# A change to a kernel

A Trainium2 kernel in raw Bass. Each change is traced through the code before it is run; then its result is given, and at the end why.

## The inputs

From the reference program:

~~~python
D_MODEL = 1024
BATCH = 1
SEQ = 256
DEPTH = 2
DEC_BATCH = 8
DEC_SEQ = 4
PAST_LEN = 1024
PAGE_SIZE = 128
HEAD_DIM = 64
MIX_W = D_MODEL
CONV_CH = MIX_W // 4
CONV_WIDTH = 31
ATTN_GROUPS = ((128, 1), (512, 4), (2048, 16))
HEADS_PER_GROUP = (MIX_W - CONV_CH) // 2 // HEAD_DIM // len(ATTN_GROUPS)
ATTN_HEADS = HEADS_PER_GROUP * len(ATTN_GROUPS)
ATTN_W = ATTN_HEADS * HEAD_DIM
ATTN_SCALE = HEAD_DIM ** -0.5
RWKV_HEADS = (MIX_W - CONV_CH - ATTN_W) // HEAD_DIM
RWKV_W = RWKV_HEADS * HEAD_DIM
LORA_DECAY = 64
LORA_AAA = 64
LORA_GATE = 128
LNX_EPS = 64e-5
ROPE_THETA = 10000.0
MEM_TOKENS = 256
XATTN_HEADS = 4
XATTN_HEAD_DIM = D_MODEL // XATTN_HEADS
D_FF = 2816
NORM_EPS = 1e-6
A_COLS = 2 * CONV_CH
B_COLS = 3 * ATTN_W
C_COLS = 3 * RWKV_W + LORA_DECAY + LORA_AAA + LORA_GATE
IN_COLS = A_COLS + B_COLS + C_COLS
F32 = jnp.float32
kernel_name = 'hymba_conv_dilated_rwkv7_macaron_step'
~~~

The reference program's inputs, by name, type and shape:

~~~text
x_prompt: float32 [1, 256, 1024]
x_sample: float32 [8, 4, 1024]
cache_conv: float32 [2, 8, 30, 256]
cache_win1_k: float32 [2, 8, 128, 2, 64]
cache_win1_v: float32 [2, 8, 128, 2, 64]
cache_win2_k: float32 [2, 8, 512, 2, 64]
cache_win2_v: float32 [2, 8, 512, 2, 64]
cache_win3_k: float32 [2, 8, 1024, 2, 64]
cache_win3_v: float32 [2, 8, 1024, 2, 64]
state_shift: float32 [2, 8, 1408]
state_wkv: float32 [2, 8, 6, 64, 64]
cache_mem_k: float32 [2, 8, 256, 4, 256]
cache_mem_v: float32 [2, 8, 256, 4, 256]
mem_prompt: float32 [1, 256, 1024]
ffn1_norm: float32 [2, 1024]
ffn1_w_gate: float32 [2, 1024, 2816]
ffn1_w_up: float32 [2, 1024, 2816]
ffn1_w_down: float32 [2, 2816, 1024]
mix_norm: float32 [2, 1024]
w_in: float32 [2, 1024, 3072]
w_out: float32 [2, 1024, 1024]
conv_w: float32 [2, 31, 256]
conv_b: float32 [2, 256]
conv_ln_g: float32 [2, 256]
conv_ln_b: float32 [2, 256]
rwkv_shift_mix: float32 [2, 1408]
rwkv_w0: float32 [2, 384]
rwkv_w_up: float32 [2, 64, 384]
rwkv_a0: float32 [2, 384]
rwkv_a_up: float32 [2, 64, 384]
rwkv_g_up: float32 [2, 128, 384]
rwkv_k_k: float32 [2, 384]
rwkv_k_a: float32 [2, 384]
rwkv_r_k: float32 [2, 6, 64]
rwkv_lnx_g: float32 [2, 384]
rwkv_lnx_b: float32 [2, 384]
xattn_norm: float32 [2, 1024]
mem_norm: float32 [2, 1024]
xattn_w_q: float32 [2, 1024, 1024]
xattn_w_kv: float32 [2, 1024, 2048]
xattn_w_o: float32 [2, 1024, 1024]
ffn2_norm: float32 [2, 1024]
ffn2_w_gate: float32 [2, 1024, 2816]
ffn2_w_up: float32 [2, 1024, 2816]
ffn2_w_down: float32 [2, 2816, 1024]
final_norm: float32 [1024]
~~~

## The kernel

This version passes the check below. Parts that the changes do not touch are left out, as marked.

~~~python
from contextlib import ExitStack
import numpy as np
import concourse.bass as bass
from concourse import mybir
F32 = mybir.dt.float32
F32R = mybir.dt.float32r
ALU = mybir.AluOpType
ACT = mybir.ActivationFunctionType
AX_X = mybir.AxisListType.X
P = 128
DEPTH, D_MODEL, D_FF = 2, 1024, 2816
TP, DEC_BATCH, DEC_SEQ = 256, 8, 4
TS = DEC_BATCH * DEC_SEQ
T = TP + TS
PAST_LEN = 1024
MEM = 256
KT = D_MODEL // P
FT = D_FF // P
HD = 64
TAPS = 31
HIST = TAPS - 1
GROUPS = ((128, 1), (512, 4), (2048, 16))
G = len(GROUPS)
CACHED = tuple(min(w, PAST_LEN) for w, _ in GROUPS)
# ... lines 25 to 28 left out
J = 3
LEVELS = (2, 4, 8, 16, 32)
HC = 2 * J * HD
CHUNKS = 7 * 32 + 8
# ... lines 33 to 39 stand in the diff
IN_SEQ = (10, 11, 12, 13, 14, 15, *range(10), *range(16, IN_TILES))
SLAB = 2048
NSLOT = 4
MEMK_EARLY = 6
K_EARLY = 4
EARLY = KT // 2
PRESUM = {"ffn1": EARLY, "mix": EARLY, "xattn": KT - 1, "ffn2": KT - 1}
EARLY_UNITS = 2
STAGES = (("ffn1", 33), ("in", 12), ("wink", 4), ("winv", 4), ("out", 4), ("q", 4), ("kv", 8),
          ("memk", 8), ("memv", 8), ("o", 4), ("ffn2", 33))
UNIT = SLAB // 2
NW = 3
CACHES = ("wink", "winv", "memk", "memv")
ORDER = [(_name, _i) for _name, _n in STAGES for _i in range(_n)]
for _i, _next in ((0, ("wink", 0)), (1, ("winv", 1))):
    ORDER.remove(("out", _i))
    ORDER.insert(ORDER.index(_next), ("out", _i))
_first = ORDER.index(("in", 0))
ORDER[_first:_first + IN_TILES // 2] = [("in", _t // 2) for _t in IN_SEQ[::2]]
# ... lines 59 to 66 left out
UNITS, NUNIT, UNIT_OF_SLAB = {}, 0, {}
# ... lines 68 to 74 left out
SLAB_OF_UNIT = {u + half: (n, half) for n, u in UNIT_OF_SLAB.items() for half in range(2)}
# ... lines 76 to 80 left out
ARENA = 23910
NSTORE = 9
PAR, NPAR = {}, 0
# ... lines 84 to 89 left out
CON, NCON = {}, 0
# ... lines 91 to 95 left out
def constants():
# ... lines 97 to 108 left out
    half = HD // 2
# ... lines 110 to 156 left out
    def done(self, ins, name=None):
        if ins is not self.last:
            self.n += 1
            ins.then_inc(self.sem, 1)
            self.last = ins
        if name is not None and self.recording:
            assert self.at.setdefault(name, self.n) == self.n, name
        return ins
# ... lines 165 to 173 left out
    def value(self, l, name):
        return l * self.total + (self.total + (self.known.get(name, 1) if self.known else 1))
# ... lines 176 to 179 left out
def program(nc, x_in, mem_in, stream, small, consts, conv_hist, wkv_in, copies, outs, known=None):
    (y_out, conv_out, kv_out, shift_out, wkv_p_out, wkv_s_out, memk_out, memv_out) = outs
    known = known or {}
    with ExitStack() as ctx:
# ... lines 184 to 187 left out
        banks8 = ctx.enter_context(nc.psum_tensor("bank", [P, 8, 512], F32))
        bank = [banks8[:, i, :] for i in range(8)]
# ... lines 190 to 196 left out
        h_lo, h_hi = split_at("h_lo", [P, KT, T], h_at), split_at("h_hi", [P, KT, T], h_at + KT * T * 4)
        w_hi = ctx.enter_context(nc.sbuf_tensor("w_hi", [P, NW, UNIT], F32R))
        w_lo = ctx.enter_context(nc.sbuf_tensor("w_lo", [P, NW, UNIT], F32R))
        par_all = sb("par_all", [P, DEPTH, NPAR])
        con = sb("con", [P, NCON])
        rs = sb("rs", [P, T])
        halves = sb("halves", [P, 2 * J])[:]
        keep_own = sb("keep_own", [P, NC_TILES])[:]
# ... lines 205 to 209 left out
        arena = sb("arena", [P, ARENA])
# ... lines 211 to 213 left out
        ident, ones, heads = c("ident", P), c("ones", P), c("heads", P)
        top = [0]
# ... lines 216 to 225 left out
        def over(name, view_start, *dims):
            return split_at(name, [P, *dims], arena_at + view_start * 4)
# ... lines 228 to 236 left out
        top[0] = KT * T
# ... lines 238 to 255 left out
        pz_own = pz.rearrange("p k (b c) -> p k b c", b=DEC_BATCH)[:, :, :, 0:P] \
            .rearrange("p k b (h c) -> p k h b c", h=4)[:, :, :, :, 0:DEC_SEQ]
        top[0] = 0
        xs = take(NC_TILES, T)
        qkv = take(3 * G, T)
        up = take(2, HIST + TP)
        us = take(2, DEC_BATCH * (HIST + DEC_SEQ))
        a_start = top[0]
        a_p, b_p, k_p, r_p = (take(J, T) for _ in range(4))
        gz, oT = (take(J, T) for _ in range(2))
        bon = h_free[:, 0:J, :]
# ... lines 267 to 269 left out
        mids = take(J, 2)
        shift_o = take(NC_TILES, 1 + DEC_BATCH)
        base2 = top[0]
# ... lines 273 to 280 stand in the diff
        top[0] = base2
        blocks0 = [take(HC) for _ in range(6)]
        xfull = [take(2 * J, P) for _ in range(2)]
# ... lines 284 to 286 left out
        blocks1 = [xs[:, 0:8, :].rearrange("p c t -> p (c t)")[:, i * HC:(i + 1) * HC] for i in range(6)]
# ... lines 288 to 291 left out
        top[0] = base2
        usel = take(DEC_BATCH, J * P)
        vsel_parts = []
        for at, n in ((a_start + 2 * 4 * CHUNKS, 4), (ARENA - 2 * 2 * T, 3), (base2 + 18 * J * P - J * P, 1)):
            vsel_parts.append(arena[:, at:at + n * J * P].rearrange("p (b c) -> p b c", b=n))
# ... lines 297 to 306 left out
        top[0] = base2
# ... lines 308 to 322 left out
        us4 = us.rearrange("p a (b t) -> p a b t", b=DEC_BATCH)
        f_p = f[:, :, 0:1 + TP]
        f_s = f[:, :, 1 + TP:].rearrange("p c (b t) -> p c b t", b=DEC_BATCH)
# ... lines 326 to 328 left out
        def bt(ap):
            return ap.rearrange("p (b t) -> p b t", t=DEC_SEQ)
        tensor_done, vector_done, scalar_done = sem("tensor_done"), sem("vector_done"), sem("scalar_done")
# ... lines 332 to 341 left out
        TL, VL, SL, PL = (Line(s, known.get(n)) for s, n in ((tensor_done, "t"), (vector_done, "v"), (scalar_done, "s"),
                                                             (pool_done, "p")))
# ... lines 344 to 347 left out
        def _(sp):
            sp.dma_start(x[:], x_in).then_inc(start_landed, 16)
            first = CON["turn"]
            sp.dma_start(con[:, 0:first], consts[:, 0:first]).then_inc(start_landed, 16)
            gains = PAR["conv_w"]
            sp.dma_start(par_all[:, :, 0:gains], small[:, :, 0:gains]).then_inc(par_landed, 16)
            flat = stream.rearrange("l n p c -> (l n) p c")
            for l in range(DEPTH):
                for n in range(NSLAB):
# ... lines 357 to 363 left out
                    if l == 0 and n == NSLOT + 4:
                        sp.dma_start(con[:, first:], consts[:, first:]).then_inc(con_landed, 16)
                        sp.dma_start(par_all[:, :, gains:], small[:, :, gains:]).then_inc(con_landed, 16)
                    if n % 5 == 4 and n // 5 < len(copies):
                        src, dst = copies[n // 5]
                        sp.dma_start(dst[l], src[l]).then_inc(copied, 16)
            sp.wait_ge(copied, 16 * 6 * DEPTH)
        @block.gpsimd
        def _(pool):
            n_stores = [0]
            def store(dst, src, name):
                pool.dma_start(dst, src).then_inc(stored, 16)
                n_stores[0] += 1
                stores[name] = n_stores[0]
            def presum(l, tag, n):
                for k in range(1, n):
# ... lines 380 to 382 left out
                    PL.done(nc.gpsimd.tensor_tensor(sq[:, 0, :], sq[:, 0, :], sq[:, k, :], ALU.add), (tag, "added", k))
            pool.sem_inc(pool_done, PL.tail)
            PL.begin_prologue()
            presum(-1, "next", EARLY)
            pool.wait_ge(con_landed, 32)
            for l in range(DEPTH):
                n_stores[0] = 0
                PL.begin_layer()
                presum(l, "mix", EARLY)
                pool.wait_ge(vector_done, VL.value(l, ("ffn1", "x", KT - 1)))
                pool.wait_ge(tensor_done, TL.value(l, ("ffn1", "down", 1)))
                pool.dma_start(us4[:, :, :, 0:HIST], conv_hist[l]).then_inc(layer_landed, 16)
                pool.wait_ge(vector_done, VL.value(l, ("glu", 1)))
                par = par_all[:, l, :]
                def products(tap):
                    for ch in range(2):
                        w = par[:, PAR["conv_w"] + ch * TAPS + tap:PAR["conv_w"] + ch * TAPS + tap + 1]
                        bias = par[:, PAR["conv_b"] + ch:PAR["conv_b"] + ch + 1]
                        out = (prod[:, tap % 2, ch, :] if tap else ycv[:, ch, :])[:, 0:TP]
                        if tap:
                            p_ = nc.gpsimd.tensor_scalar(out, up[:, ch, tap:tap + TP], w, None, ALU.mult)
                        else:
                            p_ = nc.gpsimd.tensor_scalar(out, up[:, ch, tap:tap + TP], w, bias, ALU.mult, ALU.add)
# ... lines 406 to 409 left out
                for tap in range(1, TAPS):
                    if tap + 1 < TAPS:
# ... lines 412 to 428 left out
                pool.wait_ge(scalar_done, SL.value(l, ("in", IN_TILES - 1)))
# ... lines 430 to 450 left out
        def raw_unit(u):
            n, half = SLAB_OF_UNIT[u]
            return slots[:, n % NSLOT, half * UNIT:(half + 1) * UNIT]
        def next_unit(u):
            if EXTRA - NW <= u <= EXTRA:
                return u + NW + 1 if u < EXTRA else None
            return u + NW if all(not u < end <= u + NW for end in RUN_ENDS) else None
# ... lines 458 to 480 left out
        def _(pe):
# ... lines 482 to 485 left out
            for l in range(DEPTH):
                TL.begin_layer()
                def claim(b, released_by):
                    if free[b] is not None:
                        pe.wait_ge(*free[b])
                    free[b] = reached(l, *released_by)
# ... lines 492 to 494 left out
                def split(u, k):
                    pe.wait_ge(vector_done, VL.value(l, ("lo", u)) if u >= EARLY_UNITS else VL.value(l - 1, ("next", "lo", u)))
                    return tuple(w.rearrange("p (k c) -> p k c", k=k) for w in w_halves(l, u))
                def mm3(out, lhs, rhs, start, stop):
                    mm(out, lhs[0], rhs[0], start=start, stop=False)
                    mm(out, lhs[0], rhs[1], start=False, stop=False)
                    return mm(out, lhs[1], rhs[0], start=False, stop=stop)
                def sum_squares(tag, n=T, squares=sq):
                    first = PRESUM.get(tag, 1)
                    claim(7, (SL, (tag, "rms")))
                    if first > 1:
                        l_, tag_ = next_or_own(l, tag, first - 1)
                        pe.wait_ge(pool_done, PL.value(l_, (tag_, "added", first - 1)))
                    for k in (0, *range(first, KT)):
                        l_, tag_ = next_or_own(l, tag, k)
                        pe.wait_ge(scalar_done, SL.value(l_, (tag_, "sq", k)))
                        i = mm(bank[7][:, 0:n], ones, squares[:, k, 0:n], start=k == 0, stop=k == KT - 1)
                    TL.done(i, (tag, "ss"))
                def ffn(tag):
                    for t in range(FT):
# ... lines 515 to 517 left out
                        for b, o in ((gb, 0), (ub, 1)):
                            u = UNITS[tag] + 2 * t + o
                            hi, lo_ = split(u, KT)
                            for k in range(KT):
                                if t == 0 and o == 0:
                                    l_, tag_ = next_or_own(l, tag, k)
                                    pe.wait_ge(vector_done, VL.value(l_, (tag_, "h_lo", k)))
# ... lines 525 to 527 left out
                            TL.done(i, (tag, "up" if o else "gate", t))
                            if t == 0 and o == 0:
                                sum_squares(tag)
                    for q in range(2 * FT):
                        half, t = divmod(q, FT)
                        u = UNITS[tag] + 2 * FT + q // 2
                        if q % 2 == 0:
                            hi, lo_ = split(u, 2)
                        if half == 0:
                            pe.wait_ge(vector_done, VL.value(l, (tag, "hid_lo", t)))
                        for d in range(4):
                            b = 4 + d if half == 0 else d
                            if t == 0:
                                claim(b, (VL, (tag, "x", 4 * half + d)))
                            s_ = slice(d * P, (d + 1) * P)
                            i = mm3(bank[b][:, 0:T], (hi[:, q % 2, s_], lo_[:, q % 2, s_]), (hid_hi[:, t, :], hid_lo[:, t, :]),
                                    t == 0, t == FT - 1)
                        if q % 2 == 1:
# ... lines 546 to 558 stand in the diff
                        TL.done(i, ("unit", first + t))
# ... lines 560 to 581 stand in the diff
                project(range(LORA_AT, NORM_AT))
                claim(7, (SL, "kk_norm"))
                pe.wait_ge(scalar_done, SL.value(l, "kk_sq"))
                for j in range(J):
                    i = mm(bank[7][j * 32:(j + 1) * 32, 0:T], heads[:, HD - 16:HD + 16], w_c[:, j, :], start=True, stop=True)
                TL.done(i, "kk_ss")
                project(range(NORM_AT, SPREAD_AT))
                for j in range(J):
                    b, r_ = SPREAD_BANKS[j], slice(j * 32, (j + 1) * 32)
                    claim(b, (VL, ("kk", j)))
                    pe.wait_ge(vector_done, VL.value(l, "kk_rec"))
                    TL.done(mm(bank[b][:, 0:T], con[r_, CON["spread"]:CON["spread"] + P], kk_rows[r_], start=True, stop=True),
# ... lines 594 to 602 stand in the diff
                    return a[:, j, ct * P:(ct + 1) * P] if ct < 2 else a[:, j, TP:T]
                def hh_rows(a, hh):
                    return a[hh * HD:(hh + 1) * HD]
                pair_of = ((a_p, b_p), (b_p, a_p), (k_p, a_p), (b_p, r_p), (k_p, r_p))
                def pair(ct, kind, banks):
                    for hh in range(2):
                        claim(banks[hh], (VL, ("pair", ct, kind, hh)))
                    for j in range(J):
                        for hh in range(2):
                            i = mm(bank[banks[hh]][:, j * P:(j + 1) * P], hh_rows(tile(pair_of[kind][0], j, ct), hh),
# ... lines 613 to 705 left out
                        s_ = slice(j * P, (j + 1) * P)
                        mm(bank[5][:, s_], toks[ct][:, 0, s_], um[:, s_], start=True, stop=False)
                        i = mm(bank[5][:, s_], toks[ct][:, 1, s_], toks[ct][:, 2, s_], start=False, stop=True)
                    TL.done(i, ("o_state", ct))
# ... lines 710 to 716 stand in the diff
                for ct in range(2):
                    for kind in range(2):
                        diag_pair(ct, kind, (4 * ct + 2 - 2 * kind, 4 * ct + 3 - 2 * kind))
                for m in range(len(LEVELS) + 1):
# ... lines 721 to 727 left out
                    elif m == 3:
                        token_rows(0, 2, 2)
                        token_rows(0, 0, 3)
                    elif m == 4:
# ... lines 732 to 838 left out
                def conv_sum(step):
                    claim(7, (VL, "conv_mean") if step == "mean" else (SL, "conv_std"))
                    if step == "mean":
                        pe.wait_ge(pool_done, PL.value(l, ("summed", TAPS - 1)))
                        pe.wait_ge(vector_done, VL.value(l, ("conv_s", 1)))
# ... lines 844 to 966 left out
                def out_part(t, tiles):
                    hi, lo_ = split(UNITS["out"] + t, KT)
# ... lines 969 to 1023 left out
                for n in range(4):
                    for mt in range(2):
                        claim(V_BANKS[n * 2 + mt], (SL, ("vx", n * 2 + mt)))
                    for half in range(2):
                        u = kv_unit(KT + 2 * n + half)
                        hi, lo_ = split(u, KT // 2)
# ... lines 1030 to 1081 left out
                columns("o", UNITS["o"], range(KT), (ox_hi, ox_lo), lambda k: (VL, "oxs_lo"),
# ... lines 1083 to 1085 left out
            pe.wait_ge(pool_done, PL.value(l, ("next", "added", EARLY - 1)))
            for k in (0, *range(EARLY, KT)):
# ... lines 1088 to 1092 left out
        def _(act):
            act.sem_inc(scalar_done, SL.tail)
            act.wait_ge(start_landed, 32)
            act.wait_ge(par_landed, 16)
# ... lines 1097 to 1105 stand in the diff
                    if l >= 0:
                        act.wait_ge(vector_done, VL.value(l, ("ffn2", "x", k)))
                    gained_hi(at, "ffn1", k, "next")
                    SL.done(fn(sq[:, k, :], x[:, k, :], ACT.Square), ("next", "sq", k))
                for u in range(EARLY_UNITS):
# ... lines 1111 to 1114 left out
                    if l >= 0:
                        act.wait_ge(tensor_done, TL.value(l, ("unit", NUNIT + u - NW)))
# ... lines 1117 to 1119 left out
            for l in range(DEPTH):
                SL.begin_layer()
                def split(u):
                    if u is None:
                        return
                    act.wait_ge(*landed(l, SLAB_OF_UNIT[u][0]))
                    if u >= NW and u != EXTRA:
                        act.wait_ge(tensor_done, TL.value(l, ("unit", unit_before(u))))
                    elif l and u < NW:
                        act.wait_ge(tensor_done, TL.value(l - 1, ("unit", NUNIT + u - NW)))
                    copy(w_halves(l, u)[0], raw_unit(u), ("hi", u))
                def square(tag, src, n, k, out=sq):
                    SL.done(fn(out[:, k, 0:n], src[:, k, 0:n], ACT.Square), (tag, "sq", k))
                def root(tag, rs_, n):
                    SL.done(fn(warm, con[:, CON["ones"]:CON["ones"] + 1], ACT.Sqrt))
                    act.wait_ge(tensor_done, TL.value(l, (tag, "ss")))
                    SL.done(fn(rs_[:, 0:n], bank[7][:, 0:n], ACT.Sqrt, bias=NORM_EPS, scale=1.0 / D_MODEL), (tag, "rms"))
                def rms(tag, src, rs_, n, ready, between=lambda: None, hi=None, meanwhile=lambda k: None):
                    for k in range(KT):
                        if tag == "mix" and k < EARLY:
                            continue
                        ready(k)
                        square(tag, src, n, k)
                    between()
                    root(tag, rs_, n)
                    if hi is not None:
                        for k in range(KT):
                            meanwhile(k)
                            act.wait_ge(vector_done, VL.value(l, (tag, "h", k)))
                            copy(hi[:, k, 0:n], h[:, k, 0:n], (tag, "h_hi", k))
                def ffn(tag):
                    first = UNITS[tag]
                    root(tag, rs, T)
                    for t in range(FT):
                        if t in (0, 1):
                            split(next_unit(first + 2 * t))
                        act.wait_ge(vector_done, VL.value(l, (tag, "gated", t)))
                        SL.done(fn(th[:, t % 2, :], gs[:, t % 2, :], ACT.Tanh, scale=0.5), (tag, "tanh", t))
                        if t > 1:
                            split(next_unit(first + 2 * t))
# ... lines 1160 to 1170 stand in the diff
                    gained_hi(l, "ffn1", k, "ffn1")
                for k in range(EARLY, KT):
# ... lines 1173 to 1196 stand in the diff
                SL.done(fn(tmp[0:64, 0, :], xs[0:64, C_LO, :], ACT.Tanh), "lo_tanh")
                for n in range(LORA_AT - 2, LORA_AT):
# ... lines 1199 to 1205 stand in the diff
                        else:
                            SL.done(fn((ld, aa)[kind][:, j, :], bank[b][:, 0:T], ACT.Tanh, scale=0.5,
                                       bias=halves[:, kind * J + j:kind * J + j + 1]), ("lora", kind, j))
                act.wait_ge(scalar_done, SL.value(l, ("lora", 0, J - 1)))
                SL.done(fn(ld, ld, ACT.Copy, scale=-HALF_DECAY, bias=-HALF_DECAY), "ld")
                project(LORA_AT)
                act.wait_ge(vector_done, VL.value(l, ("xs", C_K + J - 1)))
                for j in range(J):
                    SL.done(fn(w_c[:, j, :], xs[:, C_K + j, :], ACT.Square, scale=par_all[:, l, PAR["k_k"] + j:PAR["k_k"] + j + 1]),
                            "kk_sq" if j == J - 1 else None)
                project(LORA_AT + 1)
                act.wait_ge(tensor_done, TL.value(l, "kk_ss"))
                SL.done(fn(kk_rows, bank[7][0:J * 32, 0:T], ACT.Sqrt), "kk_norm")
                act.wait_ge(scalar_done, SL.value(l, ("lora", 1, J - 1)))
                for j in range(J):
                    SL.done(fn(a_p[:, j, :], aa[:, j, :], ACT.Identity, scale=half_ka[:, j:j + 1], bias=rest_ka[:, j:j + 1]),
                            "k_factor" if j == J - 1 else None)
                project(LORA_AT + 2)
                act.wait_ge(scalar_done, SL.value(l, "k_factor"))
                SL.done(fn(aa, aa, ACT.Copy, scale=0.5, bias=0.5), "aa")
                project(LORA_AT + 3)
                act.wait_ge(vector_done, VL.value(l, "centred"))
                SL.done(fn(w_c, cl, ACT.Exp), "w_c")
                SL.done(fn(w_i, cl, ACT.Exp, scale=-1.0), "w_i")
                project(LORA_AT + 4)
                act.wait_ge(vector_done, VL.value(l, "before"))
                SL.done(fn(w_p, ld, ACT.Exp), "w_p")
                SL.done(fn(wmid1, mids[:, :, 1:2], ACT.Exp), "w_mid")
                for n in range(LORA_AT + 5, IN_TILES):
# ... lines 1235 to 1241 stand in the diff
                    split(UNITS["out"] + u)
                def token_rows(ct, kind, b):
                    act.wait_ge(tensor_done, TL.value(l, ("tok", ct, kind)))
# ... lines 1245 to 1312 left out
                act.wait_ge(pool_done, PL.value(l, ("summed", TAPS - 1)))
# ... lines 1314 to 1404 left out
                def memory_keys(t):
                    act.wait_ge(tensor_done, TL.value(l, ("k", "cols", t)))
# ... lines 1407 to 1413 left out
                for t in range(KT):
                    act.wait_ge(tensor_done, TL.value(l, ("q", "cols", t)))
# ... lines 1416 to 1422 left out
                def xexp(u):
                    src = bank[u // 2][:, (u % 2) * MEM:(u % 2 + 1) * MEM] if u < 8 else bank[u - 4][:, 0:MEM]
# ... lines 1425 to 1441 left out
                def sample_probs_T():
                    act.wait_ge(vector_done, VL.value(l, "pz_clear"))
                    act.wait_ge(tensor_done, TL.value(l, ("xpT", 8)))
                    for kt in range(2):
                        src = bank[6][:, kt * P:(kt + 1) * P].rearrange("p (h b t) -> p h b t", h=4, b=DEC_BATCH)
# ... lines 1447 to 1464 left out
                for k in range(KT):
                    if k:
                        split(next_unit(UNITS["o"] + k - 1))
                    act.wait_ge(vector_done, VL.value(l, ("x_o", k)))
                    gained_hi(l, "ffn2", k, "ffn2")
                    square("ffn2", x, T, k)
                split(next_unit(UNITS["o"] + KT - 1))
# ... lines 1472 to 1476 left out
            for k in range(EARLY, KT):
                act.wait_ge(vector_done, VL.value(l, ("ffn2", "x", k)))
                square("final", x, T, k)
            root("final", rs, T)
        @block.vector
        def _(dve):
            dve.sem_inc(vector_done, VL.tail)
            dve.wait_ge(start_landed, 32)
# ... lines 1485 to 1495 stand in the diff
                    gained_lo(at, "ffn1", k, "next", l)
                for u in range(EARLY_UNITS):
                    if l == DEPTH - 1:
# ... lines 1499 to 1502 left out
                    VL.done(tt(w_lo[:, w, :], raw_unit(u), w_hi[:, w, :].bitcast(F32), ALU.subtract), ("next", "lo", u))
            VL.begin_prologue()
            next_layer(-1)
            for k in range(EARLY, KT):
                VL.done(nc.vector.memset(idle[:, k:k + 1], 0.0))
            for l in range(DEPTH):
                VL.begin_layer()
                def settle():
                    dve.wait_ge(vector_done, VL.so_far(l))
                D = VL.done
                par = par_all[:, l, :]
# ... lines 1514 to 1517 left out
                def split(u):
                    if u is not None:
                        dve.wait_ge(scalar_done, SL.value(l, ("hi", u)))
                        hi, lo_ = w_halves(l, u)
                        low(lo_, raw_unit(u), hi, ("lo", u))
                def normalise(tag, src, dst, rs_, n, parts=None, meanwhile=lambda k: None):
                    dve.wait_ge(scalar_done, SL.value(l, (tag, "rms")))
                    D(nc.vector.reciprocal(rs_[:, 0:n], rs_[:, 0:n]))
                    settle()
                    for k in range(KT + 1):
                        meanwhile(k)
                        if k < KT:
                            D(stt(dst[:, k, 0:n], src[:, k, 0:n], pr(tag, k), rs_[:, 0:n], ALU.mult, ALU.mult), (tag, "h", k))
                        if k and parts:
                            dve.wait_ge(scalar_done, SL.value(l, (tag, "h_hi", k - 1)))
                            low(parts[1][:, k - 1, 0:n], dst[:, k - 1, 0:n], parts[0][:, k - 1, 0:n], (tag, "h_lo", k - 1))
                def ffn(tag):
                    first = UNITS[tag]
                    dve.wait_ge(scalar_done, SL.value(l, (tag, "rms")))
                    D(nc.vector.reciprocal(rs[:], rs[:]))
                    for t in range(FT):
                        gb, ub = ffn_banks(t)
                        if t in (0, 1):
                            split(next_unit(first + 2 * t))
                        settle()
                        dve.wait_ge(tensor_done, TL.value(l, (tag, "gate", t)))
                        D(tt(gs[:, t % 2, :], bank[gb][:, 0:T], rs[:], ALU.mult), (tag, "gated", t))
                        settle()
                        D(tt(gs2, gs[:, t % 2, :], rs[:], ALU.mult))
                        if t > 1:
                            split(next_unit(first + 2 * t))
                        settle()
                        dve.wait_ge(scalar_done, SL.value(l, (tag, "tanh", t)))
                        D(stt(th2[:, t % 2, :], th[:, t % 2, :], 1.0, gs2, ALU.add, ALU.mult))
                        settle()
                        dve.wait_ge(tensor_done, TL.value(l, (tag, "up", t)))
                        D(tt(hid[:, t, :], th2[:, t % 2, :], bank[ub][:, 0:T], ALU.mult), (tag, "hid", t))
# ... lines 1555 to 1563 stand in the diff
                        for d in range(4):
                            k = 4 * half + d
                            if d == 0:
# ... lines 1567 to 1572 stand in the diff
                ffn("ffn1")
                dve.wait_ge(con_landed, 32)
                D(ts(half_beta, par[:, PAR["conv_beta"]:PAR["conv_beta"] + 2], 0.5, None, ALU.mult))
                D(ts(keep_own, par[:, PAR["shift"]:PAR["shift"] + NC_TILES], -1.0, 1.0, ALU.mult, ALU.add))
# ... lines 1577 to 1583 stand in the diff
                D(nc.vector.memset(up[:, :, 0:HIST], 0.0))
                settle()
                def shifted(t):
                    dve.wait_ge(scalar_done, SL.value(l, ("in", t)))
# ... lines 1588 to 1602 stand in the diff
                    for t in range(DEC_SEQ):
                        D(tt(conv_s[:, :, t, :], us4[:, ch, :, t:t + TAPS], taps.to_broadcast([P, DEC_BATCH, TAPS]), ALU.mult))
                    settle()
                    own = ycv[:, ch, TP:T]
                    D(nc.vector.tensor_reduce(own, conv_s.rearrange("p b t k -> p (b t) k"), AX_X, ALU.add))
                    settle()
                    D(ts(own, own, pr("conv_b", ch), None, ALU.add), ("conv_s", ch))
                fl = lambda a: a.rearrange("p j t -> p (j t)")
                def decay():
                    dve.wait_ge(scalar_done, SL.value(l, "ld"))
                    D(nc.vector.tensor_tensor_scan(fl(cl), c("scan", J * T), fl(ld), 0.0, ALU.mult, ALU.add))
                    settle()
                    for ct in range(2):
                        D(cp(mids[:, :, ct:ct + 1], cl[:, :, ct * P + 63:ct * P + 64]))
                def centre():
                    settle()
# ... lines 1619 to 1635 left out
                def bonus():
                    settle()
                    for j in range(J):
                        D(stt(oT[:, j, :], xs[:, C_R + j, :], pr("r_k", j), k2[:, j, :], ALU.mult, ALU.mult), ("rkr", j))
                def prime():
                    dve.wait_ge(scalar_done, SL.value(l, "w_p"))
                    D(stt(a_p, kk, -1.0, w_p, ALU.mult, ALU.mult))
                    D(tt(b_p, kk, aa, ALU.mult))
                    settle()
                    D(tt(b_p, b_p, w_i, ALU.mult), "primed")
                def keys_and_receptances():
                    D(tt(k_p, k2, w_i, ALU.mult))
                    D(tt(r_p, xs[:, C_R:C_R + J, :], w_c, ALU.mult), "k_and_r")
                def before():
                    settle()
                    D(tt(ld, cl, ld, ALU.subtract), "before")
# ... lines 1652 to 1666 stand in the diff
                        decay()
                    elif n == LORA_AT + 1:
                        centre()
                    elif n == LORA_AT + 2:
                        before()
                    elif n == LORA_AT + 3:
                        key_norms()
                    elif n == SPREAD_AT - 1:
                        keys()
                    elif n == SPREAD_AT:
                        bonus()
                    elif n == SPREAD_AT + 1:
                        prime()
                    elif n == SPREAD_AT + 2:
# ... lines 1681 to 1692 left out
                def pair(ct, kind, banks):
                    for hh in range(2):
                        src = j3(bank[banks[hh]][:, 0:J * P])
# ... lines 1696 to 1736 left out
                def rope(i6):
                    dve.wait_ge(tensor_done, TL.value(l, ("turn", i6)))
# ... lines 1739 to 1850 left out
                def unit(u):
# ... lines 1852 to 1893 left out
                for t in range(KT):
                    dve.wait_ge(tensor_done, TL.value(l, ("out", "cols", t)))
# ... lines 1896 to 1912 left out
                def row_max(hd):
                    src, u = two_units(hd)
                    dve.wait_ge(tensor_done, TL.value(l, ("xs", u.stop - 1)))
# ... lines 1916 to 1918 left out
                def weigh(hd):
                    src, u = two_units(hd)
# ... lines 1921 to 1926 left out
                dve.wait_ge(tensor_done, TL.value(l, ("xs", 7)))
# ... lines 1928 to 1945 left out
                for t in range(KT):
                    dve.wait_ge(tensor_done, TL.value(l, ("o", "cols", t)))
# ... lines 1948 to 1963 left out
def pack_ffn(i, l, tag):
    gate, up = (i[tag + n][l].reshape(D_MODEL, FT, P) for n in ("_w_gate", "_w_up"))
# ... lines 1966 to 1991 left out
def pack_small(i, l):
    c0 = in_order()[:NC_TILES * P] - 1664
    def cols(v):
# ... lines 1995 to 2027 left out
def build(nc, arrays, known):
# ... lines 2029 to 2031 left out
    for g in (1, 2, 3):
        for n in "kv":
            size = (CACHED[g - 1] - DEC_SEQ) * P
            dst = nc.dram_tensor(f"out_win{g}{n}", (DEPTH, DEC_BATCH, size), F32, kind="ExternalOutput").ap()
# ... lines 2036 to 2066 left out
    return tuple(np.ascontiguousarray(a) for a in out)
# ... lines 2068 to 2076 left out
~~~

## The check

Each version is built for the chip and then run in the instruction-level simulator with its race detector on. The run must end, and the outputs must be finite and agree with the reference within bounds. A version can fail by a data race, a semaphore race, a deadlock, NaN or inf, wrong values, a read of memory that it has not written, or a refusal by the build. The simulator fills memory that was never written with NaN and refuses most reads of bytes that still belong to an earlier tile. The race detector takes semaphore waits and drains, with what follows from them, as order. Queue order serves between TensorE's matmuls and transposes, except in the row-tile case below; on another engine it does not order a compute instruction's write after an earlier compute instruction's read, whatever the distance. It also counts as data races, when nothing orders them, two engines on one PSUM bank and 32-partition quadrant, reads included; two matmuls from different row tiles of one tiling mode into one bank and quadrant; and two Pool instructions in which different Q7 cores both read or both write the same 16 partitions, the cores being counted from each operand's start partition. A wait on an engine's compute instruction covers its earlier compute instructions. Most reads of SBUF or PSUM bytes last written under another tensor's name are refused, padding included.

## Change 1, to the kernel above

~~~diff
--- before.py
+++ after.py
@@ -33,7 +33,9 @@
 K_BANKS = (1, 2, 3, 6, 0, 7)
 V_BANKS = (6, 7, 6, 7, 0, 1, 2, 3)
 LORA_AT, NORM_AT, SPREAD_AT = 11, 13, 17
-SPREAD_BANKS = (0, 1, 7)
+SPREAD_BANKS = (4, 5, 7)
+RAW = 6
+IN_BANKS = tuple((n + 4) % 7 for n in range(7))
 C_LO, C_G, C_K, C_R, C_V = 0, 1, 2, 5, 8
 NC_TILES = 11
 IN_TILES = 24
@@ -273,8 +275,10 @@
         f = take(NC_TILES, 1 + TP + DEC_BATCH * (1 + DEC_SEQ))
         wid = 1 + TP + DEC_BATCH * (1 + DEC_SEQ)
         ld, cl, w_c, w_p, w_i = (take(J, T) for _ in range(5))
-        conv_s = arena[:, top[0] - 4 * J * T:top[0] - 4 * J * T + TS * TAPS].rearrange("p (b t k) -> p b t k", t=DEC_SEQ, k=TAPS)
         aa, kk = (take(J, T) for _ in range(2))
+        conv_s = arena[:, top[0] - J * T:top[0] - J * T + TS * TAPS].rearrange("p (b t k) -> p b t k", t=DEC_SEQ, k=TAPS)
+        gates = ld[:, 0:2, :]
+        xg_hi, xg_lo = (over(name, ARENA - n * KT * T, KT, T) for name, n in (("xg_hi", 2), ("xg_lo", 1)))
         k2 = xs[:, C_K:C_K + J, :]
         tmp = oT
         kk_rows = tmp[0:J * 32, 2, :]
@@ -546,13 +550,13 @@
                             TL.done(i, ("unit", u))
                         if t == FT - 1:
                             TL.done(i, (tag, "down", half))
-                def columns(tag, first, tiles, src, src_name, banks, reader):
+                def columns(tag, first, tiles, src, src_name, banks, reader, waits_at=0):
                     for t in tiles:
                         b = banks[t % len(banks)]
                         claim(b, reader(t))
                         hi, lo_ = split(first + t, KT)
                         for k in range(KT):
-                            if t == 0:
+                            if t == waits_at:
                                 pe.wait_ge(*reached(l, *src_name(k)))
                             i = mm3(bank[b][:, 0:src[0].shape[2]], (hi[:, k, :], lo_[:, k, :]), (src[0][:, k, :], src[1][:, k, :]),
                                     k == 0, k == KT - 1)
@@ -560,22 +564,37 @@
                         TL.done(i, (tag, "cols", t))
                 ffn("ffn1")
                 pe.wait_ge(con_landed, 32)
-                sum_squares("mix")
                 def in_reader(n):
                     t = IN_SEQ[n]
                     if t in (11, 13):
                         return VL, ("glu", (t - 11) // 2)
+                    if n < RAW:
+                        return VL, ("raw", n)
                     return SL, ("in", t)
+                def project_raw(n):
+                    b = IN_BANKS[n % 7]
+                    claim(b, in_reader(n))
+                    hi, lo_ = split(UNITS["in"] + n, KT)
+                    for k in range(KT):
+                        if n == 0:
+                            pe.wait_ge(vector_done, VL.value(l, ("mix", "x_lo", k)))
+                        i = mm3(bank[b][:, 0:T], (hi[:, k, :], lo_[:, k, :]), (xg_hi[:, k, :], xg_lo[:, k, :]), k == 0, k == KT - 1)
+                    TL.done(i, ("unit", UNITS["in"] + n))
+                    TL.done(i, ("in", "cols", n))
                 def project(tiles):
-                    columns("in", UNITS["in"], tiles, (h_hi, h_lo), lambda k: (VL, ("mix", "h_lo", k)), range(7), in_reader)
-                project(range(LORA_AT))
+                    columns("in", UNITS["in"], tiles, (h_hi, h_lo), lambda k: (VL, ("mix", "h_lo", k)), IN_BANKS, in_reader, RAW)
+                project_raw(0)
+                sum_squares("mix")
+                for n in range(1, RAW):
+                    project_raw(n)
+                project(range(RAW, LORA_AT))
                 lora = par_all[:, l, PAR["lora"]:PAR["lora"] + 2 * J * P]
                 pe.wait_ge(scalar_done, SL.value(l, "lo_tanh"))
                 pe.wait_ge(vector_done, VL.value(l, "lo_gate"))
                 for kind, rows, off, src in ((0, slice(0, 64), 0, tmp[0:64, 0, :]), (1, slice(64, P), 0, xs[64:P, C_LO, :]),
                                              (2, slice(0, P), J * P, xs[:, C_G, :])):
                     for j in range(J):
-                        b = (kind * J + j) % 7
+                        b = IN_BANKS[(kind * J + j) % 7]
                         claim(b, (SL, ("lora", kind, j)))
                         i = mm(bank[b][:, 0:T], lora[rows, off + j * P:off + (j + 1) * P], src, start=True, stop=True)
                         TL.done(i, ("lora", kind, j))
@@ -594,9 +613,9 @@
                             ("kk_spread", j))
                 project(range(SPREAD_AT, IN_TILES))
                 for j in range(J):
-                    claim(3 + j, (SL, ("bonus", j)))
+                    claim(j, (SL, ("bonus", j)))
                     pe.wait_ge(vector_done, VL.value(l, ("rkr", J - 1)))
-                    TL.done(mm(bank[3 + j][:, 0:T], heads, oT[:, j, :], start=True, stop=True), ("bonus", j))
+                    TL.done(mm(bank[j][:, 0:T], heads, oT[:, j, :], start=True, stop=True), ("bonus", j))
                 def vt(j, ct):
                     return xs[:, C_V + j, ct * P:(ct + 1) * P] if ct < 2 else xs[:, C_V + j, TP:T]
                 def tile(a, j, ct):
@@ -710,7 +729,10 @@
                 def turn(i6):
                     b = 2 + i6 % 2
                     claim(b, (VL, ("rope", i6)))
-                    pe.wait_ge(scalar_done, SL.value(l, ("in", 15 + i6)))
+                    if i6:
+                        pe.wait_ge(scalar_done, SL.value(l, ("in", 15 + i6)))
+                    else:
+                        pe.wait_ge(vector_done, VL.value(l, ("raw", RAW - 1)))
                     i = mm(bank[b][:, 0:T], c("turn", P), qkv[:, i6, :], start=True, stop=True)
                     TL.done(i, ("turn", i6))
                 pe.wait_ge(vector_done, VL.value(l, "primed"))
@@ -1097,9 +1119,9 @@
             fn = nc.scalar.activation
             def copy(out, in_, name=None):
                 return SL.done(nc.scalar.copy(out, in_), name)
-            def gained_hi(l, tag, k, name):
+            def gained_hi(l, tag, k, name, dst=h_hi):
                 g = PAR[tag] + k
-                SL.done(fn(h_hi[:, k, :], x[:, k, :], ACT.Copy, scale=par_all[:, l, g:g + 1]), (name, "hi", k))
+                SL.done(fn(dst[:, k, :], x[:, k, :], ACT.Copy, scale=par_all[:, l, g:g + 1]), (name, "hi", k))
             def next_layer(l):
                 at = min(l + 1, DEPTH - 1)
                 for k in range(EARLY):
@@ -1160,11 +1182,12 @@
                         split(next_unit(first + 2 * t + 1))
                         act.wait_ge(vector_done, VL.value(l, (tag, "hid", t)))
                         copy(hid_hi[:, t, :], hid[:, t, :], (tag, "hid_hi", t))
-                    for u in range(first + 2 * FT, first + 3 * FT):
+                    for u in range(first + 2 * FT, first + 3 * FT - (tag == "ffn1")):
                         split(next_unit(u))
                         if tag == "ffn1" and u == first + 2 * FT + FT // 2 + 3:
                             act.wait_ge(vector_done, VL.value(l, (tag, "x", EARLY - 1)))
                             for k in range(EARLY):
+                                gained_hi(l, "mix", k, "mix", xg_hi)
                                 square("mix", x, T, k)
                 for k in range(EARLY, KT):
                     act.wait_ge(vector_done, VL.value(l - 1, ("ffn2", "x", k)))
@@ -1173,24 +1196,41 @@
                     square("ffn1", x, T, k)
                 split(EARLY_UNITS)
                 ffn("ffn1")
-                rms("mix", x, rs, T, lambda k: act.wait_ge(vector_done, VL.value(l, ("ffn1", "x", k))), hi=h_hi)
+                for k in range(EARLY, KT):
+                    act.wait_ge(vector_done, VL.value(l, ("ffn1", "x", k)))
+                    gained_hi(l, "mix", k, "mix", xg_hi)
+                for k in range(EARLY, KT):
+                    square("mix", x, T, k)
+                split(UNITS["in"] + NW - 1)
+                root("mix", rs, T)
+                split(UNITS["in"] + NW)
+                for k in range(KT):
+                    if k in (2, 5):
+                        split(UNITS["in"] + NW + 1 + (k == 5))
+                    act.wait_ge(vector_done, VL.value(l, ("mix", "h", k)))
+                    copy(h_hi[:, k, :], h[:, k, :], ("mix", "h_hi", k))
+                split(UNITS["in"] + NW + 3)
+                for ch in range(2):
+                    act.wait_ge(vector_done, VL.value(l, ("raw", 2 + 2 * ch)))
+                    SL.done(fn(gates[:, ch, :], gates[:, ch, :], ACT.Tanh, scale=0.5), ("in", 12 + 2 * ch))
+                act.wait_ge(vector_done, VL.value(l, "halves"))
+                act.wait_ge(vector_done, VL.value(l, ("raw", 0)))
+                t = IN_SEQ[0]
+                SL.done(fn(xs[:, t, 0:TP], f_p[:, t, 1:], ACT.Copy, scale=keep_own[:, t:t + 1]))
+                SL.done(fn(bt(xs[:, t, TP:T]), f_s[:, t, :, 1:], ACT.Copy, scale=keep_own[:, t:t + 1]), ("in", t))
+                for n in (NW + 4, NW + 5):
+                    split(UNITS["in"] + n)
                 def project(n):
-                    t, b = IN_SEQ[n], n % 7
-                    if t in (11, 13):
-                        split(next_unit(UNITS["in"] + n))
-                        return
+                    t, b = IN_SEQ[n], IN_BANKS[n % 7]
                     act.wait_ge(tensor_done, TL.value(l, ("in", "cols", n)))
                     if t < NC_TILES:
                         copy(f_p[:, t, 1:], bank[b][:, 0:TP])
                         copy(f_s[:, t, :, 1:], bt(bank[b][:, TP:T]))
                         SL.done(fn(xs[:, t, :], bank[b][:, 0:T], ACT.Copy, scale=keep_own[:, t:t + 1]), ("in", t))
-                    elif t in (12, 14):
-                        SL.done(fn(w_i[:, (t - 12) // 2, :], bank[b][:, 0:T], ACT.Tanh, scale=0.5), ("in", t))
                     else:
                         copy(qkv[:, t - 15, :], bank[b][:, 0:T], ("in", t))
                     split(next_unit(UNITS["in"] + n))
-                act.wait_ge(vector_done, VL.value(l, "halves"))
-                for n in range(LORA_AT - 2):
+                for n in range(RAW, LORA_AT - 2):
                     project(n)
                 act.wait_ge(vector_done, VL.value(l, ("xs", C_G)))
                 SL.done(fn(tmp[:, 1, :], xs[:, C_G, :], ACT.Tanh, scale=0.5), "g_tanh")
@@ -1199,7 +1239,7 @@
                     project(n)
                 for kind in range(3):
                     for j in range(J):
-                        b = (kind * J + j) % 7
+                        b = IN_BANKS[(kind * J + j) % 7]
                         act.wait_ge(tensor_done, TL.value(l, ("lora", kind, j)))
                         if kind == 2:
                             copy(gz[:, j, :], bank[b][:, 0:T], ("lora", kind, j))
@@ -1235,7 +1275,7 @@
                     project(n)
                 for j in range(J):
                     act.wait_ge(tensor_done, TL.value(l, ("bonus", j)))
-                    copy(bon[:, j, :], bank[3 + j][:, 0:T], ("bonus", j))
+                    copy(bon[:, j, :], bank[j][:, 0:T], ("bonus", j))
                 act.wait_ge(vector_done, VL.value(l, "primed"))
                 act.dma_start(wkv_s, wkv_in[l]).then_inc(wkv_landed, 16)
                 for u in range(2):
@@ -1485,11 +1525,11 @@
             dve.wait_ge(par_landed, 16)
             tt, ts, stt = nc.vector.tensor_tensor, nc.vector.tensor_scalar, nc.vector.scalar_tensor_tensor
             cp = nc.vector.tensor_copy
-            def gained_lo(l, tag, k, name, by):
+            def gained_lo(l, tag, k, name, by, hi=h_hi, dst=h_lo, kind="h_lo"):
                 g = PAR[tag] + k
                 dve.wait_ge(scalar_done, SL.value(by, (name, "hi", k)))
-                VL.done(stt(h_lo[:, k, :], x[:, k, :], par_all[:, l, g:g + 1], h_hi[:, k, :].bitcast(F32), ALU.mult, ALU.subtract),
-                        (name, "h_lo", k))
+                VL.done(stt(dst[:, k, :], x[:, k, :], par_all[:, l, g:g + 1], hi[:, k, :].bitcast(F32), ALU.mult, ALU.subtract),
+                        (name, kind, k))
             def next_layer(l):
                 at = min(l + 1, DEPTH - 1)
                 for k in range(EARLY):
@@ -1555,9 +1595,15 @@
                         split(next_unit(first + 2 * t + 1))
                         dve.wait_ge(scalar_done, SL.value(l, (tag, "hid_hi", t)))
                         low(hid_lo[:, t, :], hid[:, t, :], hid_hi[:, t, :], (tag, "hid_lo", t))
+                    def raw_lo(k):
+                        gained_lo(l, "mix", k, "mix", l, xg_hi, xg_lo, "x_lo")
                     for half in range(2):
-                        for u in range(first + 2 * FT + half * FT // 2, first + 2 * FT + (half + 1) * FT // 2):
+                        middle = first + 2 * FT + half * FT // 2
+                        for u in range(middle, middle + FT // 2 - (half == 1 and tag == "ffn1")):
                             split(next_unit(u))
+                            if tag == "ffn1" and half == 1 and u == middle + 4:
+                                for k in range(EARLY):
+                                    raw_lo(k)
                         if half and tag == "ffn2":
                             VL.begin_tail()
                             next_layer(l)
@@ -1567,6 +1613,10 @@
                                 dve.wait_ge(tensor_done, TL.value(l, (tag, "down", half)))
                             D(stt(x[:, k, :], bank[4 + d if half == 0 else d][:, 0:T], 0.25, x[:, k, :], ALU.mult, ALU.add),
                               (tag, "x", k))
+                            if half and tag == "ffn1" and d:
+                                raw_lo(k - 1)
+                        if half and tag == "ffn1":
+                            raw_lo(KT - 1)
                 for k in range(EARLY, KT):
                     gained_lo(l, "ffn1", k, "ffn1", l)
                 split(EARLY_UNITS)
@@ -1577,7 +1627,11 @@
                 D(ts(half_ka, par[:, PAR["k_a"]:PAR["k_a"] + J], 0.5, None, ALU.mult))
                 D(ts(rest_ka, par[:, PAR["k_a"]:PAR["k_a"] + J], -0.5, 1.0, ALU.mult, ALU.add))
                 D(ts(halves, par[:, PAR["w0"]:PAR["w0"] + 2 * J], 0.5, None, ALU.mult), "halves")
-                normalise("mix", x, h, rs, T, (h_hi, h_lo))
+                split(UNITS["in"] + NW - 1)
+                def between(k):
+                    if k in (0, 2, 5):
+                        split(UNITS["in"] + NW + (0, 2, 5).index(k))
+                normalise("mix", x, h, rs, T, (h_hi, h_lo), between)
                 D(nc.vector.memset(f_p[:, :, 0:1], 0.0))
                 D(cp(f_s[:, :, :, 0], par[:, PAR["state_shift"]:PAR["state_shift"] + NC_TILES * 8]
                      .rearrange("p (c b) -> p c b", b=DEC_BATCH)))
@@ -1588,15 +1642,32 @@
                     D(stt(xs[:, t, 0:TP], f_p[:, t, 0:TP], pr("shift", t), xs[:, t, 0:TP], ALU.mult, ALU.add))
                     own = bt(xs[:, t, TP:T])
                     D(stt(own, f_s[:, t, :, 0:DEC_SEQ], pr("shift", t), own, ALU.mult, ALU.add), ("xs", t))
-                def gated_unit(ch, n):
+                def gate_in(ch):
+                    n = 2 + 2 * ch
+                    dve.wait_ge(tensor_done, TL.value(l, ("in", "cols", n)))
+                    D(tt(gates[:, ch, :], bank[IN_BANKS[n]][:, 0:T], rs[:], ALU.mult), ("raw", n))
+                def gated_unit(ch):
+                    b = IN_BANKS[1 + 2 * ch]
                     dve.wait_ge(scalar_done, SL.value(l, ("in", 12 + 2 * ch)))
-                    D(ts(w_i[:, ch, :], w_i[:, ch, :], 0.5, 0.5, ALU.mult, ALU.add))
-                    settle()
-                    dve.wait_ge(tensor_done, TL.value(l, ("in", "cols", n)))
+                    D(stt(gates[:, ch, :], gates[:, ch, :], 1.0, rs[:], ALU.add, ALU.mult))
+                    settle()
                     if ch == 0:
                         dve.wait_ge(layer_landed, 16 * l + 16)
-                    D(tt(up[:, ch, HIST:], w_i[:, ch, 0:TP], bank[n % 7][:, 0:TP], ALU.mult))
-                    D(tt(us4[:, ch, :, HIST:], bt(w_i[:, ch, TP:T]), bt(bank[n % 7][:, TP:T]), ALU.mult), ("glu", ch))
+                    D(stt(up[:, ch, HIST:], gates[:, ch, 0:TP], 0.5, bank[b][:, 0:TP], ALU.mult, ALU.mult))
+                    D(stt(us4[:, ch, :, HIST:], bt(gates[:, ch, TP:T]), 0.5, bt(bank[b][:, TP:T]), ALU.mult, ALU.mult), ("glu", ch))
+                split(UNITS["in"] + NW + 3)
+                for ch in range(2):
+                    gate_in(ch)
+                t = IN_SEQ[0]
+                D(tt(f_p[:, t, 1:], bank[IN_BANKS[0]][:, 0:TP], rs[:, 0:TP], ALU.mult))
+                D(tt(f_s[:, t, :, 1:], bt(bank[IN_BANKS[0]][:, TP:T]), bt(rs[:, TP:T]), ALU.mult), ("raw", 0))
+                split(UNITS["in"] + NW + 4)
+                for ch in range(2):
+                    gated_unit(ch)
+                dve.wait_ge(tensor_done, TL.value(l, ("in", "cols", RAW - 1)))
+                D(tt(qkv[:, 0, :], bank[IN_BANKS[RAW - 1]][:, 0:T], rs[:], ALU.mult), ("raw", RAW - 1))
+                split(UNITS["in"] + NW + 5)
+                shifted(t)
                 def conv_samples(ch):
                     taps = par[:, PAR["conv_w"] + ch * TAPS:PAR["conv_w"] + (ch + 1) * TAPS].unsqueeze(1)
                     settle()
@@ -1652,15 +1723,13 @@
                 def gate():
                     dve.wait_ge(scalar_done, SL.value(l, "g_tanh"))
                     D(ts(xs[:, C_G, :], tmp[:, 1, :], 0.5, 0.5, ALU.mult, ALU.add), "lo_gate")
-                for n in range(IN_TILES):
+                for n in range(RAW, IN_TILES):
                     t = IN_SEQ[n]
                     if t < NC_TILES:
                         shifted(t)
-                    elif t in (12, 14):
-                        gated_unit((t - 12) // 2, n - 1)
                     split(next_unit(UNITS["in"] + n))
-                    if n in (5, 6):
-                        conv_samples(n - 5)
+                    if n in (LORA_AT - 1, SPREAD_AT - 2):
+                        conv_samples(int(n > LORA_AT))
                     elif n == LORA_AT - 3:
                         gate()
                     elif n == LORA_AT:
~~~

### Trace

1. The diff in order.
 - Constants: SPREAD_BANKS becomes (4,5,7), RAW=6, IN_BANKS=(4,5,6,0,1,2,3).
 - Arena: conv_s moves to the last J*T words taken (kk) and beyond. gates aliases ld[:,0:2]. xg_hi and xg_lo are new names over the arena's last 2*KT*T words.
 - PE: columns gets waits_at. The first six "in" tiles use xg through project_raw, and raw 0 precedes the mix sum of squares. Lora and bonus banks move. turn(0) waits on the vector engine.
 - ACT: gained_hi takes a destination. The last ffn1 split moves out of the loop. The rms("mix") call is opened up, with splits in+2 to in+8 placed by hand. Gate tanh and xs tile 10 change source.
 - DVE: raw_lo runs in ffn1's second half. Splits are placed by hand. gate_in, gated_unit, f tile 10 and qkv 0 are scaled by rs. conv_samples runs at n=10 and n=15.

2. Arena offsets. T=288 and J*T=864. xs is 0..3168, qkv ..5760, up ..6332, us ..6876, a_p to r_p ..10332, and gz/oT ..12060. Apart from left-out lines, mids and shift_o bring base2 to 12165. Then f ends at 15432, ld..w_i at 19752, aa at 20616, kk at 21480. xg_hi is 23910-4608=19302..21606 and xg_lo is 21606..23910, so they end exactly at ARENA. xg_hi overlaps w_i, aa, kk and conv_s (20616..21608), and conv_s also touches two words of xg_lo.

3. Can a later writer hit xg while it is read? Readers are the PE's raw tiles 0..5 and DVE's raw_lo. conv_samples(0) comes after `dve.wait_ge(tensor_done, ... ("in", "cols", RAW - 1))`, which covers all six tiles. ACT writes aa only after waiting for ("lora",1,j); PE issued that later, after waiting for "lo_gate". w_i is written later still. Ordered.

4. Can xg be written over live ffn1 data? ACT writes xg_hi 0..3 after `("ffn1","x",EARLY-1)`, while PE still reads hid_hi and hid_lo. The hid layout is left out. Three hid-sized buffers take 3*22*288=19008 words, so 19302 is compatible with placement from zero, but that is not shown. The gate temporaries are finished by then: x 3 follows all their DVE uses. No fault is printed.

5. Is each xg read fed under its own name? ACT writes `dst[:, k, :]` for xg_hi k=0..3 early and 4..7 after ffn1's x. raw_lo waits for ("mix","hi",k) and writes ("mix","x_lo",k). PE at n=0 waits for all eight x_lo, and DVE's waits bring in xg_hi. DVE's read of x[k] just after writing it is ordered through ACT: ACT waited on that x and DVE waits on ACT.

6. Does ffn1's second half deadlock? ACT reaches middle+3, splits, waits for x 3 (DVE half 0), and then writes the hi parts. DVE reaches middle+4, whose split needs ACT's next hi, issued after those writes. DVE's raw_lo(4) follows x 5; ACT has already left its loop and waits only for x 4. Neither waits in a circle.

7. Are the weight splits complete? The next unit is u+3. The ffn loops now stop at u=in-2, giving in+1. Both engines then issue in+2, then in+3, in+4, in+5 at k=0/2/5 (ACT's in+3 just before the loop), then in+6, in+7, in+8. The n=6 projection supplies in+9. No unit is missing or repeated.

8. Do these splits stall? ACT's in+2 needs a finished ffn unit. root needs "ss", behind raw 0, whose weights in+0 are ready. in+3 needs raw 0. in+4 at k=2 needs raw 1; in+5 at k=5 needs raw 2, whose lo DVE issued before normalise. DVE at k=2 has already issued h 0 and h 1, so ACT can get there. in+6 needs raw 3, and its lo in+3 came at k=0. in+7 and in+8 need raw 4 and raw 5, whose lo parts came at k=2 and k=5. ACT's wait for raw 4's result is served by gate_in(1), which precedes DVE's in+7 split. All progress.

9. PSUM banks. Raw 0..5 use 4,5,6,0,1,2. Bank 4 was the first half's down output, released by ("ffn1","x",0). Reader names match the DVE reads: raw 0 on bank 4, glu 0 on IN_BANKS[1]=5, raw 2 on 6, glu 1 on 0, raw 4 on 1, raw 5 on 2. Tiles 6..10 use 3,4,5,6,0; tiles 7..10 claim against those names, and tile 6, on bank 3, against ("ffn1","x",7). Lora uses the same IN_BANKS expression on both sides. Do spread banks 4 and 5 close a cycle? They were tiles 14 and 15, freed by ACT projections that need "centred" from DVE n=12, not kk. Bonus uses bank j in PE and ACT. No collision.

10. gates. DVE writes after a tensor wait, ACT applies tanh in place after ("raw",2+2ch), and DVE waits for ("in",12+2ch), multiplies by rs, settles, and uses factor 0.5. The value is 0.5(tanh+1)*rs*raw, the sigmoid gate times the normalised value. ACT's later lora write into ld is behind lo_gate, after both glu. Each DVE operation has one PSUM input.

11. Tile 10. DVE writes f_p and f_s tile 10, and ACT copies with keep_own after "halves" and ("raw",0). shifted(10) waits for ("in",10), and gated_unit's settle orders DVE's own f writes. xs tile 10 starts at word 2880, past a KT*T=2304 block at the arena's start. qkv 0 is written by DVE after ffn1; turn(0) waits for ("raw",5). Any other wait on ("in",15) stands in left-out lines.

12. Does conv_s at n=15 destroy kk? key_norms runs at n=14 and keys at n=16. The spread matmul waits for kk_rec, and its bank is released by ("kk",j), so kk from the spread is written in keys, after n=15. The body of key_norms is left out, so an earlier kk write cannot be excluded, but nothing printed shows one. conv_s begins where aa ends, so live aa is safe. The 128 words past kk carry xg bytes already consumed.

13. h_lo waits moved with `waits_at`: columns tests t == 6, the first tile on h. Tiles 7 onwards follow on PE.

14. The forecast is a pass. The riskiest access is xg_hi over w_i, aa, kk and the tail; it is closed by the cols RAW-1 wait and the lora chain. What remains is the unseen hid layout and the key_norms body.

Verdict before the run: it passes the check (chance of passing: 77 in 100).

### Result

The version was refused by the build.

~~~text
AssertionError: SBUF tensor xg_hi_59 offset=209432 not aligned to 32
  line 281, in program: xg_hi, xg_lo = (over(name, ARENA - n * KT * T, KT, T) for name, n in (("xg_hi", 2), ("xg_lo", 1)))
  line 281, in <genexpr>: xg_hi, xg_lo = (over(name, ARENA - n * KT * T, KT, T) for name, n in (("xg_hi", 2), ("xg_lo", 1)))
  line 229, in over: return split_at(name, [P, *dims], arena_at + view_start * 4)
  line 195, in split_at: return nc.alloc_sbuf_tensor_at(name, shape, F32R, offset=offset)
~~~

## Trying a fix

The message says that `xg_hi` is to stand at byte offset 209432, which is not a multiple of 32. The offset is `arena_at + view_start * 4`. Its view start is `ARENA - 2 * KT * T` = 23910 - 4608 = 19302 words, or 77208 bytes, so `arena_at` is 132224, itself a multiple of 32. The start leaves 6 words over a multiple of 8. `xg_lo`, at word 21606, has the same slip and would be refused next, because `KT * T` = 2304 is a multiple of 8. The added line with `xg_hi, xg_lo` set this off. Both starts have to be multiples of 8 words inside the arena. Rounding the end down to 23904 supplies 19296 and 21600. Raising `ARENA` would also move the `ARENA - 2 * 2 * T` view and take more SBUF, so the new line is the narrower place.

~~~diff
--- before.py
+++ after.py
@@ -279,5 +279,5 @@
         conv_s = arena[:, top[0] - J * T:top[0] - J * T + TS * TAPS].rearrange("p (b t k) -> p b t k", t=DEC_SEQ, k=TAPS)
         gates = ld[:, 0:2, :]
-        xg_hi, xg_lo = (over(name, ARENA - n * KT * T, KT, T) for name, n in (("xg_hi", 2), ("xg_lo", 1)))
+        xg_hi, xg_lo = (over(name, ARENA // 8 * 8 - n * KT * T, KT, T) for name, n in (("xg_hi", 2), ("xg_lo", 1)))
         k2 = xs[:, C_K:C_K + J, :]
         tmp = oT
~~~

The byte offsets become 209408 and 218624, both multiples of 32, and the buffers end six words before the arena does. `xg_hi` reaches six words lower into `w_i`, and `conv_s` now covers six more words of `xg_lo`; the wait for `RAW - 1` and the later gate chain order both. The remaining risk is a fault hidden by the build's refusal, above all in the left-out ffn layout or `key_norms`. A pass is likelier than not. Chance of passing: 73 in 100.

The patched version failed with a data race.

~~~text
RaceCondition: Single-core race (core 0)
WRITE(arena) without proper synchronization with prior op READ(xg_lo_60) which is PE instruction #1722, but this WRITE is only synchronized with PE instructions through #1714.
Prior Instruction I-2987 :  PE Matmult out=[dt.float32@bank_set+1024:[[4096, 128], [1, 288]]] in=[dt.float32r@xg_lo_60_set+576:[[2304, 128], [1, 288]], dt.float32r@w_hi_set+2304:[[3072, 128], [1, 128]]] start_tensor_calc=False stop_tensor_calc=False tile_size=(128, 128) tile_position=(0, 0) 
[cut]
~~~

### A second try, on top of the first

The first fault is gone: the version builds, and a race that the refusal hid now shows. The message is cut before it names the writer. The prior read is the PE's with `xg_lo` at +576, so k=2, output at +1024, which is bank 2, hence `project_raw(5)`. It is the eighth matmul of that tile, so #1714 is raw 4's last. `gate_in(1)` waits for raw 4, and Pool starts its products after ("glu", 1), which carries only that wait. The writer is likely Pool's tap 0 into `ycv`: if `ycv` lies at `ARENA - 6 * T`, word 22182, it falls on k=2's words 22176 to 22464. The change set this off by putting `xg_lo` there. Pool has to wait for raw 5 before `products`; that covers `prod` as well.

~~~diff
--- before.py
+++ after.py
@@ -398,4 +398,5 @@
                 pool.dma_start(us4[:, :, :, 0:HIST], conv_hist[l]).then_inc(layer_landed, 16)
                 pool.wait_ge(vector_done, VL.value(l, ("glu", 1)))
+                pool.wait_ge(tensor_done, TL.value(l, ("in", "cols", RAW - 1)))
                 par = par_all[:, l, :]
                 def products(tap):
~~~

The wait counts the last matmul of raw 5, the last reader of `xg_hi` and `xg_lo`, so every later Pool write into the arena follows all those reads. Raw 5 waits for nothing that Pool does after this point, so no circle forms. The writer was inferred, since the message is cut and the placement of `ycv` is left out; another early arena write, or a later fault in left-out lines, could still fail the run. Chance of passing: 77 in 100.

The patched version passed the check.

The run confirms that both starts are accepted and that Pool's added wait closes the race; the patched version was not run on a chip. The place of `ycv` stays a guess at left-out lines. The patch cures both faults and gives up Pool's overlap with raw tile 5.

## Why change 1 failed

Two rules decide the case. The first comes from the message: a tensor placed by hand needs a byte offset that is a multiple of 32. The Trainium skill's page "SBUF — State Buffer" asks only that an operand start at a multiple of its element size, which the refused offset does; the builder asks for more. Before the change no printed line placed a tensor by counting back from `ARENA`.

The second is that a write must be ordered after every earlier read of its bytes, on whichever engine it runs. A semaphore wait orders it only behind the instructions which that wait covers, and ("glu", 1) stands in front of DVE's wait for raw 5. Before the change the projections read `h_hi` and `h_lo`, which are not placed at the arena's end, so Pool's wait for the gated unit was enough there.

On a chip. The build refuses this version, so no program exists and nothing reaches a chip.

The trace in hindsight. Step 2 went wrong. It computed "xg_hi is 23910-4608=19302..21606", checked the end against `ARENA` and the overlaps, and never took the start to bytes. The printed `arena_at + view_start * 4` and `ARENA = 23910` show that a start counted back from the arena's end inherits 6 words over a multiple of 8. Only an arena base off by a matching 8 bytes could have made up for it, and that was not asked.

Step 3, "Can a later writer hit xg while it is read?", went wrong too. It names DVE and ACT, skips Pool and concludes "Ordered." The printed wait for `("glu", 1)` in front of `products` shows that Pool is not held behind raw tile 5. Where `prod` and `ycv` lie is left out, so the bytes could not be checked from the print, but the missing order could. Step 14 repeats the conclusion with "it is closed by the cols RAW-1 wait".

Step 9 overstates one dependency: it says that the ACT projections of tiles 14 and 15 both need "centred", but `project(LORA_AT + 3)`, which is tile 14, stands before that wait, and of the two only tile 15 follows it. Its conclusion about the banks does not suffer. As counted from the printed lines, the sums of step 2, and the counts in steps 7 and 12, hold.

To carry over. When a change places a tensor at a computed offset, above all one counted back from an arena's end, reduce the byte offset modulo the builder's 32. When it overlays live buffers, list the writers on every engine, Pool included, and for each find the last reader that its waits cover.
